# A change to a kernel

A Trainium2 kernel in raw Bass. Each change is traced through the code before it is run; then its result is given, and at the end why.

## The inputs

From the reference program:

~~~python
D_MODEL = 1024
BATCH = 1
SEQ = 256
DEPTH = 2
N_MIXERS = 3
GDN_DK = 128
GDN_DV = 128
GDN_HEADS = D_MODEL // GDN_DK
GDN_CONV = 4
GDN_CHUNK = 64
GDN_QK = GDN_HEADS * GDN_DK
GDN_V = GDN_HEADS * GDN_DV
GDN_IN = 2 * GDN_QK + 2 * GDN_V + 2 * GDN_HEADS
MOBA_DH = 128
MOBA_HEADS = D_MODEL // MOBA_DH
MOBA_BLOCK = 256
MOBA_TOPK = 3
MOBA_QBLOCK = 16
ROPE_THETA = 500000.0
ROPE_DIMS = MOBA_DH // 4
RET_DK = 256
RET_DV = 512
RET_HEADS = D_MODEL // RET_DK
RET_CHUNK = 128
XPOS_BASE = 10000.0
D_FF = ((8 * D_MODEL + 3 * 256 - 1) // (3 * 256)) * 256
DEEPNORM_ALPHA = (2 * DEPTH) ** 0.25
DEEPNORM_BETA = (8 * DEPTH) ** -0.25
LN_EPS = 1e-5
NORM_EPS = 1e-6
NEG_INF = -1e30
F32 = jnp.float32
DEPTH_2 = 1
GRID_W = 64
CTX_LEN = 256
FF_HALF = 2816
F_GROUPS = 4
F_GROUP_DIM = 128
F_WIDTH = F_GROUPS * F_GROUP_DIM
M_HEADS = 4
M_HEAD_DIM = 256
M_WIDTH = M_HEADS * M_HEAD_DIM
CONV_K = 3
CHUNK = 128
N_ADA = 9
EPS = 1e-6
COL_F = 0
COL_Q = COL_F + F_WIDTH
def setup_inputs(seed=0):
    out = dict(first_inputs(seed))
    for name, value in second_inputs(seed + 1).items():
        if name != "x":
            out[name + "_2"] = value
    return out
def setup_inputs(seed=0):
    import zlib
    import numpy as np
    out = dict(_drawn_inputs(seed))
    spreads = {}
    factors = {'a_norm_g': 21.558, 'conv_b_2': 40.029, 'head_g_2': 4.151}
    for name, (base, spread) in spreads.items():
        noise = np.random.default_rng([zlib.crc32(name.encode()), seed]).standard_normal(out[name].shape)
        drawn = base * np.exp(spread * noise) if base else spread * noise
        out[name] = jnp.asarray(drawn.astype(out[name].dtype))
    for name, factor in factors.items():
        out[name] = (out[name] * factor).astype(out[name].dtype)
    return out
~~~

## The kernel

This version passes the check below. Parts that the changes do not touch are left out, as marked.

~~~python
from contextlib import ExitStack
import numpy as np
import concourse.bass as bass
from concourse import mybir
F32 = mybir.dt.float32
F32R = mybir.dt.float32r
ALU = mybir.AluOpType
ACT = mybir.ActivationFunctionType
AX = mybir.AxisListType.X
P = 128
T = 256
TT = T // P
D = 1024
KD = D // P
FF = 2816
KF = FF // P
# ... lines 17 to 21 left out
RING = 3
# ... lines 23 to 50 left out
TABLES = {}
# ... lines 52 to 56 left out
N_TABLE = sum(w for _, w in TABLES.values())
def shape_tables():
# ... lines 59 to 68 left out
    half = 16
# ... lines 70 to 79 left out
    table = np.zeros((P, N_TABLE), np.float32)
# ... lines 81 to 88 left out
    def __init__(self, name, n, kind, src, k=KD, evicted=None, own=None):
        self.name, self.n, self.kind, self.src, self.k = name, n, kind, src, k
        self.evicted, self.own = evicted, own
        self.cut, self.bank, self.last_in, self.before = [0] * n, [0] * n, [None] * n, 0
def walk(q, body, only=None):
# ... lines 94 to 98 left out
def build(nc, A, out):
# ... lines 100 to 106 left out
    ah = sb("ah", [P, KD, T], F32R)
    al = sb("al", [P, KD, T], F32R)
    x0 = sb("x0", [P, TT, D])
    x1 = sb("x1", [P, TT, D])
    gb = sb("gb", [P, 2, D])
    table = sb("table", [P, N_TABLE])
    cols = sb("cols", [P, 4, P])
# ... lines 114 to 130 left out
    xn = at("xn", 66, [P, TT, D])
    tadd = at("tadd", 74, [P, 2, 512])
    ps = [ctx.enter_context(nc.psum_tensor(f"ps{n}", [P, 512], F32)) for n in range(8)]
# ... lines 134 to 142 left out
    def S(name, value=None):
        old, ended = TAKES_OVER.get(name, (name, 0))
        if old not in sems:
            sems[old] = ctx.enter_context(nc.semaphore(old))
        return sems[old] if value is None else (sems[old], value + ended)
# ... lines 148 to 183 left out
    def ada_columns(w):
        v = w.rearrange("(k p) n -> p k n", p=P)
        def src(j, slot):
            dst = raw[:, slot, :].rearrange("p (k n) -> p k n", k=2)
            part, kk = j // 4, j % 4
# ... lines 189 to 192 left out
    segs = {}
    order = [
# ... lines 195 to 222 left out
        segs[q.name] = q
# ... lines 224 to 226 left out
    for c, (q, j) in enumerate(CUTS):
        q.cut[j] = c
# ... lines 229 to 232 left out
        if q.evicted:
# ... lines 234 to 238 left out
            else:
                ring = (ring + 1) % RING
# ... lines 241 to 243 left out
    ADA_IN_FRONT = {("g_out", 3): range(0, 12), ("up0", 2): range(12, 15), ("m_qkv", 2): [15],
                    ("m_out", 3): range(16, 28), ("up1", 2): range(28, 31), ("up1", 4): [31],
# ... lines 246 to 249 left out
    place = {(q.name, j): r for r, (q, j) in enumerate(LOADS)}
    def evicted(name, j):
        q = segs[name]
        return S(q.evicted, q.before + j + 1)
    def bank_free(pe, q, j):
# ... lines 255 to 261 stand in the diff
        return S("used", segs[name].cut[j] + 1)
    def load_stream(sp):
        for r, (q, j) in enumerate(LOADS):
            if r >= RING:
                last, i = LOADS[r - RING]
                if last is ada_w:
                    sp.wait_ge(*S("ada_used", i + 1))
                else:
# ... lines 270 to 275 stand in the diff
        act.wait_ge(*S(f"landed{r % RING}", 32 * (r // RING) + 32))
        wait_from(act, *S("used", c - RING + 1))
        act.copy(whi[:, c % RING, :], raw[:, r % RING, :]).then_inc(S("hi_ready"), 1)
    def cut_lo(dve, c):
# ... lines 280 to 282 left out
        dve.tensor_tensor(wlo[:, c % RING, :], raw[:, r % RING, :], whi[:, c % RING, :].bitcast(F32),
                          ALU.subtract).then_inc(S("lo_ready"), 1)
    def cut_ahead(eng, c):
        if c + RING < len(CUTS):
            if eng is nc.scalar:
                cut_hi(eng, c + RING)
            else:
                cut_lo(eng, c + RING)
    def start_cuts(eng):
        for c in range(RING):
            if eng is nc.scalar:
# ... lines 294 to 296 left out
    def products(pe, out_ap, pairs):
        last = None
        n = len(pairs)
# ... lines 300 to 306 stand in the diff
            slot = c % RING
# ... lines 308 to 329 stand in the diff
            if q.kind == "A2":
                w = [p[:, slot, :].rearrange("p (k n) -> p k n", k=4) for p in (whi, wlo)]
                half, first = j % 2, j - j % 2
                for tt in range(TT):
                    if not half and q.evicted:
# ... lines 335 to 340 stand in the diff
                            last = pe.matmul(ps[q.bank[first + tt]][:, :], x[:, 4 * half + kk, cols_], y[:, kk, :],
                                             start=(half == 0 and kk == 0 and i == 0),
                                             stop=(half == 1 and kk == 3 and i == 2))
                    if tt == 0 and j == q.n - 1 and not q.evicted:
                        last.then_inc(S("tile0"), 1)
                last.then_inc(S("used"), 1)
                more(j)
# ... lines 348 to 351 left out
            if turn and j == 0:
                for kh in range(2):
                    pe.wait_ge(*S("act_lo", 4 * turn + kh + 3))
                    for f in range(2):
                        cols_ = slice(f * P, f * P + P)
# ... lines 357 to 360 left out
                last.then_inc(S("used"), 1)
                more(j)
                return
            for f in range(2):
                pairs = []
                for k in range(q.k):
                    cols_ = slice(f * P, f * P + P)
# ... lines 368 to 374 left out
            last.then_inc(S("used"), 1)
# ... lines 376 to 401 left out
    for g, members in enumerate(groups):
# ... lines 403 to 405 left out
            r += n
    GROUP_ROWS = [sum(n for _, _, n in m) for m in groups]
# ... lines 408 to 416 stand in the diff
                act.dma_start(prow[r:r + n, g, :], src).then_inc(S("params_in"), 16)
        act.dma_start(a_log, A["a_a_log"].broadcast_to([P, 8])).then_inc(S("params_in"), 16)
# ... lines 419 to 424 stand in the diff
    def params_pe(pe):
        pe.wait_ge(*S("tables_in", 16))
        pe.wait_ge(*S("params_in", 16 * N_PARAM_DMA))
        for g in range(4):
            n = GROUP_ROWS[g]
            last = pe.transpose(ps[3][:, g * P:g * P + n], prow[0:n, g, :], ident[0:n, 0:n])
        last.then_inc(S("cols_ps"), 1)
    def params_act(act):
        act.wait_ge(*S("cols_ps", 1))
        for g in range(4):
            n = GROUP_ROWS[g]
            last = act.copy(cols[:, g, 0:n], ps[3][:, g * P:g * P + n])
            last.then_inc(S("cols_ready"), 1)
    TURN_BANK = (4, 4, 4, 4, 0, 0, 0, 4, 4)
    def turn_pe(pe, n, src):
        bank0 = TURN_BANK[n]
        for b in range(4):
            tt, kh = b // 2, b % 2
# ... lines 443 to 449 stand in the diff
            last.then_inc(S("turned"), 1)
    def feat(buf, b):
        tt, kh = b // 2, b % 2
        return buf[:, 4 * kh:4 * kh + 4, tt * P:tt * P + P]
    def turn_act(act, n, last_of=None):
        for b in range(4):
            if n:
                act.wait_ge(*S("shifted", 4 * (n - 1) + b + 1))
                src = turn_buf(n, b)
            else:
                act.wait_ge(*S("turned", b + 1))
                src = bank(4 + b, 4)
            if last_of:
                act.wait_ge(*used(last_of, segs[last_of].n - 1))
            act.copy(feat(ah, b), src).then_inc(S("act_hi"), 1)
# ... lines 465 to 468 left out
    def turn_dve(dve, n, scale=None):
        deep = 4 if n in (1, 2, 3, 8) else 2
        def lo(b):
            dve.wait_ge(*S("act_hi", 4 * n + b + 1))
            dve.tensor_tensor(feat(al, b), turn_buf(n, b) if n else bank(4 + b, 4),
                              feat(ah, b).bitcast(F32), ALU.subtract).then_inc(S("act_lo"), 1)
        if not n:
            for b in range(4):
                lo(b)
            return
        for b in range(4):
            if b >= deep:
                lo(b - deep)
                dve.wait_ge(*S("act_lo", 4 * n + b - deep + 1))
            dve.wait_ge(*S("turned", 4 * n + b + 1))
            g = scale(4 * (b % 2)).unsqueeze(2).to_broadcast([P, 4, P])
            dve.tensor_tensor(turn_buf(n, b), bank(TURN_BANK[n] + b, 4), g, ALU.mult).then_inc(S("scaled"), 1)
        for b in range(4 - deep, 4):
            lo(b)
    def turn_pool(pool, n, shift):
        for b in range(4):
            pool.wait_ge(*S("scaled", 4 * (n - 1) + b + 1))
            v = turn_buf(n, b)
            pool.tensor_tensor(v, v, shift(4 * (b % 2)).unsqueeze(2).to_broadcast([P, 4, P]),
                               ALU.add).then_inc(S("shifted"), 1)
# ... lines 494 to 496 left out
    def ln_sum(dve, n, i, tt, h):
        c = slice(512 * h, 512 * h + 512)
        dve.scalar_tensor_tensor(x0[:, tt, c], x0[:, tt, c], ALPHA, ps[4 + 2 * tt + h][:, :],
                                 ALU.mult, ALU.add).then_inc(S("ln_sum"), 1)
        dve.wait_ge(*S("ln_sum", 4 * n + i + 1))
        dve.bn_stats(bn[:, tt, h, :], x0[:, tt, c]).then_inc(S("ln_stats"), 1)
    def ln_aggr(dve, n, i, tt):
        dve.wait_ge(*S("ln_stats", 4 * n + i))
        dve.bn_aggr(mv[:, tt, :], bn[:, tt, 0:2, :].rearrange("p h s -> p (h s)"))\
# ... lines 506 to 518 stand in the diff
        dve.wait_ge(*used(q.name, 1))
        wait_from(dve, *S("ln_done", 2 * n))
        ln_sum(dve, n, 0, 0, 0)
        ln_sum(dve, n, 1, 1, 0)
        cut_ahead(dve, q.cut[1])
        cut_ahead(dve, q.cut[2])
        if n == 0:
            ada_sum_dve(dve, 2)
        dve.wait_ge(*tile0(q.name))
        ln_sum(dve, n, 2, 0, 1)
        ln_aggr(dve, n, 3, 0)
        dve.wait_ge(*used(q.name, q.n - 1))
        ln_sum(dve, n, 3, 1, 1)
        ln_aggr(dve, n, 4, 1)
    def ln_rows(dve, n, rows_sem="rows_ready"):
        for tt in range(TT):
# ... lines 535 to 538 left out
            dve.tensor_scalar(xn[:, tt, :], x0[:, tt, :], rstd[:, tt:tt + 1], nmr[:, tt:tt + 1],
                              ALU.mult, ALU.add).then_inc(S(rows_sem), 1)
    def ln_pool(pool, n):
        for tt in range(TT):
            pool.wait_ge(*S("ln_aggr", 2 * n + tt + 1))
# ... lines 544 to 550 left out
        for tt in range(TT):
# ... lines 552 to 583 left out
    def ffn_act(act, n, gate=None, up_work=None, down_work=None):
        q = segs[f"up{n}"]
        def hi(j):
            act.wait_ge(*S("hid", j + (KF * n + 1)))
            act.copy(fh[:, j, :], f_act[:, j % RING, :]).then_inc(S("hid_hi"), 1)
        def body(j, c, b):
            act.wait_ge(*S("used", c + 1))
            act.activation(f_sig[:, j % RING, :], ps[b][:, 0:T], ACT.Silu).then_inc(S("silu"), 1)
# ... lines 592 to 605 left out
    def ffn_dve(dve, n, up_work=None, down_work=None):
        q = segs[f"up{n}"]
        def lo(j):
            dve.wait_ge(*S("hid_hi", j + (KF * n + 1)))
            dve.tensor_tensor(fl[:, j, :], f_act[:, j % RING, :],
                              fh[:, j, :].bitcast(F32), ALU.subtract).then_inc(S("hid_lo"), 1)
        def body(j, c, b):
            dve.wait_ge(*S("silu", j + (KF * n + 1)))
            wait_from(dve, *S("hid_lo", j + (KF * n - RING + 1)))
# ... lines 615 to 675 left out
    def gates_pe(pe, n, out_bank):
        pe.wait_ge(*S("gates_cut", min(2 * n + 2, 4)))
        if n == 1:
            pe.wait_ge(*S("gate_row", 4))
        if n == 2:
            pe.wait_ge(*S("k_tok", 4))
        for tt in range(TT):
            pairs = []
            c = slice(tt * P, tt * P + P)
            for k in range(KD):
                pairs += [(ah[:, k, c], swh[:, k, :]), (ah[:, k, c], swl[:, k, :]),
                          (al[:, k, c], swh[:, k, :])]
            last = products(pe, ps[out_bank][:, 16 * tt:16 * tt + 16], pairs)
# ... lines 689 to 696 stand in the diff
                for tt in range(TT):
                    pe.matmul(ps[7][:, 128 + 16 * tt:136 + 16 * tt], tab("uf"), g_g[:, tt, :],
                              start=True, stop=True)
# ... lines 700 to 702 left out
                pe.wait_ge(*S("cols_ready", 4))
            if 2 <= j < 10:
                pe.wait_ge(*S("squares", j - 1))
                for f in (2 * j - 4, 2 * j - 3):
                    for tt in range(TT):
# ... lines 708 to 712 left out
    def gdn_gates_act(act):
        act.wait_ge(*S("params_in", 16 * N_PARAM_DMA))
        act.activation(g_ea, a_log, ACT.Exp).then_inc(S("exp_a"), 1)
        act.wait_ge(*S("ba", 2))
        act.activation(bexp, ba[:, :, 0:8], ACT.Exp, scale=-1.0).then_inc(S("exp_b"), 1)
        act.activation(g_exp, g_exp, ACT.Exp, scale=-1.0).then_inc(S("exp_s"), 1)
        act.wait_ge(*S("exp_b", 1))
        act.activation(lnb, bexp, ACT.Ln, bias=1.0).then_inc(S("ln_b"), 1)
        act.wait_ge(*S("exp_s", 1))
        act.activation(g_ln, g_exp, ACT.Ln, bias=1.0).then_inc(S("ln_s"), 1)
    def gdn_gates_dve(dve):
        dve.wait_ge(*S("tables_in", 16))
        dve.tensor_copy(identr[:, :], ident).then_inc(S("masks"), 1)
        dve.tensor_scalar(negr[:, :], tab("uf"), -1.0, float(2 ** 100), ALU.add, ALU.mult)\
           .then_inc(S("masks"), 1)
        dve.wait_ge(*S("gates_ps", 1))
        dve.tensor_copy(ba, ps[7][:, 0:32].rearrange("p (t c) -> p t c", t=2)).then_inc(S("ba"), 1)
        dve.wait_ge(*S("ba", 1))
        dve.wait_ge(*S("params_in", 16 * N_PARAM_DMA))
        dve.tensor_tensor(ba[:, :, 8:16], ba[:, :, 8:16],
                          dt_bias.unsqueeze(1).to_broadcast([P, 2, 8]), ALU.add).then_inc(S("soft"), 1)
        dve.wait_ge(*S("soft", 1))
        dve.tensor_scalar(g_max, ba[:, :, 8:16], 0.0, None, ALU.max).then_inc(S("soft"), 1)
        dve.tensor_scalar(g_exp, ba[:, :, 8:16], -1.0, None, ALU.mult).then_inc(S("soft"), 1)
        dve.wait_ge(*S("soft", 3))
        dve.tensor_tensor(g_exp, g_exp, ba[:, :, 8:16], ALU.max).then_inc(S("ba"), 1)
        dve.wait_ge(*S("exp_b", 1))
        dve.tensor_scalar(beta, bexp, 1.0, None, ALU.add).then_inc(S("soft"), 1)
        dve.wait_ge(*S("soft", 4))
        dve.reciprocal(beta, beta).then_inc(S("beta"), 1)
        dve.wait_ge(*S("ln_b", 1))
        dve.tensor_scalar(lnb, lnb, 104.0, None, ALU.min).then_inc(S("soft"), 1)
        dve.wait_ge(*S("ln_s", 1))
        dve.tensor_tensor(g_ln, g_ln, g_max, ALU.add).then_inc(S("soft"), 1)
        dve.wait_ge(*S("soft", 6))
        dve.wait_ge(*S("exp_a", 1))
        dve.scalar_tensor_tensor(g_g, g_ln, -1.0, g_ea.unsqueeze(1).to_broadcast([P, 2, 8]),
# ... lines 750 to 755 stand in the diff
            act.activation(qkv[:, 2 * j:2 * j + 2, :].rearrange("p a t -> p (a t)"),
                           conv_y[:, j % RING, :], ACT.Silu).then_inc(S("conv"), 1)
        def body(j, c, b):
            act.wait_ge(*S("used", c + 1))
            wait_from(act, *S("conv", j - RING + 1))
            for f in range(2):
                act.activation(conv_y[:, j % RING, T * f:T * f + T], ps[b][:, T * f:T * f + T], ACT.Copy,
                               scale=col("a_conv", j * 2 + (3 * 24 + f))).then_inc(S("tap3"), 1)
# ... lines 764 to 769 stand in the diff
        def body_z(j, c, b):
            act.wait_ge(*S("used", c + 1))
            act.activation(gz[:, 2 * j:2 * j + 2, :].rearrange("p a t -> p (a t)"), ps[b][:, :],
                           ACT.Silu).then_inc(S("taken_a"), 1)
            cut_ahead(act, c)
# ... lines 775 to 780 left out
    def gdn_in_dve(dve):
        q = segs["g_qkv"]
        def body(j, c, b):
            for s in (1, 2, 3):
                for f in range(2):
                    y = conv_y[:, j % RING, T * f + s:T * f + T]
# ... lines 787 to 789 left out
                        dve.wait_ge(*S("taps", j * 5 + (2 * (s - 2) + f + 1)))
                    done = "taken_d" if (s, f) == (3, 1) else "taps"
                    dve.scalar_tensor_tensor(y, ps[b][:, T * f:T * f + T - s],
# ... lines 793 to 798 stand in the diff
                   .then_inc(S("cum"), 1)
        walk(q, body)
        dve.wait_ge(*S("norms_ps", 8))
        sums = ps[3][:, 64:96].rearrange("p (t c) -> p t c", t=2)
        dve.tensor_scalar(g_norm[:, :, 0:8], sums[:, :, 0:8], EPS, float(P), ALU.add, ALU.mult)\
           .then_inc(S("norms"), 1)
        dve.tensor_scalar(g_norm[:, :, 8:16], sums[:, :, 8:16], EPS, None, ALU.add).then_inc(S("norms"), 1)
        def body_z(j, c, b):
            cut_ahead(dve, c)
# ... lines 808 to 810 left out
    def gdn_logs_dve(dve):
# ... lines 812 to 814 left out
        dve.scalar_tensor_tensor(log_q, g_norm[:, :, 0:8], -0.5, cum, ALU.mult, ALU.add).then_inc(S("logs"), 1)
        dve.scalar_tensor_tensor(log_b, g_norm[:, :, 8:16], -0.5, cum, ALU.mult, ALU.add).then_inc(S("logs"), 1)
# ... lines 817 to 820 left out
        dve.tensor_tensor(kscale[:, 0, :], log_k[:, 0, :], total[:, 0, :], ALU.add).then_inc(S("logs"), 1)
# ... lines 822 to 833 left out
        tt, g = n // 2, n % 2
# ... lines 835 to 875 left out
        tt, g = n // 2, n % 2
# ... lines 877 to 889 left out
        tt, g = n // 2, n % 2
# ... lines 891 to 911 left out
        tt, g = n // 2, n % 2
# ... lines 913 to 1078 left out
    def norm_pool(pool, n):
        r = g_rn[:, n // 2, HG * (n % 2):HG * (n % 2) + HG]
        pool.wait_ge(*S("osum", n + 1))
        pool.tensor_scalar(r, r, 1.0 / P, EPS, ALU.mult, ALU.add).then_inc(S("omean"), 1)
# ... lines 1083 to 1085 left out
        tt, g = n // 2, n % 2
# ... lines 1087 to 1090 left out
        tt, g = n // 2, n % 2
# ... lines 1092 to 1103 left out
    def split_act(act, n):
        act.wait_ge(*S("gated", n + 1))
        act.copy(split_of(ah, n), gated(n)).then_inc(S("g_hi"), 1)
    def split_dve(dve, n):
        dve.wait_ge(*S("g_hi", n + 1))
        dve.tensor_tensor(split_of(al, n), gated(n), split_of(ah, n).bitcast(F32),
                          ALU.subtract).then_inc(S("g_lo"), 1)
# ... lines 1111 to 1160 left out
        for tt in range(TT):
# ... lines 1162 to 1191 left out
        for tt in range(TT):
# ... lines 1193 to 1224 left out
        for tt in range(TT):
# ... lines 1226 to 1245 left out
    def att_in_pe(pe):
        def more(j):
# ... lines 1248 to 1250 left out
    def att_in_act(act):
        q = segs["m_qkv"]
        def body(j, c, b):
            if j % 2:
                act.wait_ge(*S("used", c + 1))
# ... lines 1256 to 1266 left out
        for tt in range(TT):
# ... lines 1268 to 1280 left out
    def att_pe(pe):
# ... lines 1282 to 1295 left out
        def scores(h):
            if h == 0:
                pe.wait_ge(*S("qkt", 8))
            wait_from(pe, *S("scored", h - 1))
# ... lines 1300 to 1303 left out
        def turned(h):
            pe.wait_ge(*S("probs", h + 1))
            wait_from(pe, *S("pt", h - 1))
# ... lines 1307 to 1310 left out
        def values(h):
            pe.wait_ge(*S("pt", h + 1))
# ... lines 1313 to 1315 left out
            c = slice(h * P, h * P + P)
            pt = a_pt[:, h % 2, :]
            pe.matmul(b[:, 0:P], a_v[:, 0, c], pt[:, 0:P], start=True, stop=True)
            pe.matmul(b[:, P:T], a_v[:, 0, c], pt[:, P:2 * P], start=True, stop=False)
            pe.matmul(b[:, P:T], a_v[:, 1, c], pt[:, 2 * P:3 * P], start=False, stop=True)\
# ... lines 1321 to 1323 left out
        for h in range(8):
# ... lines 1325 to 1327 left out
                ada_chunk_pe(pe, 22 + h)
            if h in (1, 4):
# ... lines 1330 to 1335 stand in the diff
            tt, g = n // 4, n % 4
            act.wait_ge(*S("qkt_ps", n + 1))
            act.copy(a_t[:, HG * g:HG * g + HG, tt * P:tt * P + P], bank(ATT_BANKS[n % 4], HG))\
               .then_inc(S("qkt"), 1)
        def out_parts(h):
            act.wait_ge(*S("att_o", h + 1))
            wait_from(act, *S("o_lo", h - 1))
            act.copy(a_o[:, h % 2, :], ps[h % 2][:, 0:T]).then_inc(S("o_copy"), 1)
            act.wait_ge(*S("o_copy", h + 1))
            act.copy(ah[:, h, :], a_o[:, h % 2, :]).then_inc(S("o_hi"), 1)
        def exps(h):
            act.wait_ge(*S("row_max", h + 1))
            for tt, c in ((0, slice(0, P)), (1, slice(P, 384))):
# ... lines 1349 to 1352 left out
        for h in range(8):
# ... lines 1354 to 1357 left out
            act.copy(a_pt[:, h % 2, :], ps[6 + h % 2][:, 0:384]).then_inc(S("pt"), 1)
# ... lines 1359 to 1363 left out
    def att_dve(dve):
        def maxima(h):
# ... lines 1366 to 1368 left out
            dve.scalar_tensor_tensor(s, ps[4 + h % 2][:, 0:384], A_SCALE, tab("causal"),
                                     ALU.mult, ALU.add).then_inc(S("scored"), 1)
            dve.wait_ge(*S("scored", h + 1))
# ... lines 1372 to 1398 left out
    def lo_part(dve, h):
        dve.wait_ge(*S("o_hi", h + 1))
        dve.tensor_tensor(al[:, h, :], a_o[:, h % 2, :], ah[:, h, :].bitcast(F32), ALU.subtract)\
           .then_inc(S("o_lo"), 1)
# ... lines 1403 to 1416 left out
    def ada_chunk_pe(pe, j):
        part, kk = j // 4, j % 4
        r = place["ada", j]
        pe.wait_ge(*S(f"landed{r % RING}", 32 * (r // RING) + 32))
# ... lines 1421 to 1444 left out
    def ada_cols_pe(pe, part):
        pe.wait_ge(*S("ada_row", part + 1))
        for f in range(2):
            last = pe.transpose(ada_bank(part)[:, 256 + f * P:256 + f * P + P], ada_row(part)[:, f * P:f * P + P], ident)
        last.then_inc(S("ada_cols"), 1)
    def ada_take_pe(pe, todo):
        for kind, i in todo:
# ... lines 1452 to 1457 left out
    def silu_c_act(act, n):
        act.wait_ge(*S("cols_ready", 4))
        act.wait_ge(*S("silu_zero", n + 1))
        for w, name in enumerate(("c", "c_ctx")):
            act.activation(silu_c(3 * n)[:, :, w], col(name, 0, 8), ACT.Silu).then_inc(S("silu_c"), 1)
# ... lines 1463 to 1473 left out
    def mods_dve(dve):
        dve.wait_ge(*S("ada", ADA_PARTS))
        for i, (w, scale, _, g) in enumerate(MODS):
            dve.scalar_tensor_tensor(mod_g[:, i, :], ada[:, 8 * scale:8 * scale + 8, w], 1.0,
                                     col("norm_g", 8 * g, 8), ALU.add, ALU.mult).then_inc(S("mods"), 1)
# ... lines 1479 to 1481 left out
    def ones_pool(pool):
        pool.wait_ge(*used("down3", segs["down3"].n - 1))
# ... lines 1484 to 1513 left out
    def gate_rows_act(act, n, h):
# ... lines 1515 to 1517 left out
        wait_from(act, *S("res_scaled", 4 * n))
        act.copy(gb[:, 0, 512 * h:512 * h + 512], ps[3][:, :]).then_inc(S("gate_row"), 1)
    res_ss = sm(4).rearrange("p (t h) -> p t h", t=2)
    res_rn, rms_ss = sm(2), sm(2)
    def res_square(act, tt, h):
# ... lines 1523 to 1534 stand in the diff
        res_square(act, 0, 0)
        res_square(act, 1, 0)
        cut_ahead(act, q.cut[1])
        cut_ahead(act, q.cut[2])
        act.wait_ge(*tile0(q.name))
        res_square(act, 0, 1)
        act.wait_ge(*used(q.name, q.n - 1))
        res_square(act, 1, 1)
    def res_pool(pool, n, x=None):
        for tt in range(TT):
            r = res_rn[:, tt:tt + 1]
            pool.wait_ge(*S("res_sq", 4 * n + (4 if tt else 3 if n == 2 else 2)))
            pool.tensor_tensor(r, res_ss[:, tt, 0:1], res_ss[:, tt, 1:2], ALU.add).then_inc(S("res_a"), 1)
            pool.wait_ge(*S("res_a", 4 * n + 2 * tt + 1))
            pool.tensor_scalar(r, r, 1.0 / D, EPS, ALU.mult, ALU.add).then_inc(S("res_a"), 1)
            pool.wait_ge(*S("res_a", 4 * n + 2 * tt + 2))
            pool.tensor_tensor(r, r, half_neg[:, 0:1], ALU.pow).then_inc(S("res_rn"), 1)
        if x is not None:
            for tt in range(TT):
                pool.wait_ge(*S("res_scaled", 4 * n + 2 * tt + 2))
                pool.tensor_tensor(x[:, tt, :], x[:, tt, :], xn[:, tt, :], ALU.add).then_inc(S("res"), 1)
    def res_dve(dve, n, x=None):
        dve.wait_ge(*S("gate_row", 2 * n + 2))
        for tt in range(TT):
            dve.wait_ge(*S("res_rn", 2 * n + tt + 1))
            for h in range(2):
# ... lines 1561 to 1567 stand in the diff
        if n == 0:
            act.wait_ge(*S("ln_done", 6))
            act.wait_ge(*S("turned", 16))
        for tt in range(TT):
            act.wait_ge(*S(sem, count + step * tt))
            act.activation(xn[:, tt, :], x[:, tt, :], ACT.Square, accum_out=rms_ss[:, tt:tt + 1])\
               .then_inc(S("rms_sq"), 1)
    def rms_pool(pool, n):
        for tt in range(TT):
            c = rms_ss[:, tt:tt + 1]
            pool.wait_ge(*S("rms_sq", 2 * n + tt + 1))
            pool.tensor_scalar(c, c, 1.0 / D, EPS, ALU.mult, ALU.add).then_inc(S("rms_mean"), 1)
# ... lines 1580 to 1582 left out
        for tt in range(TT):
# ... lines 1584 to 1616 left out
    def conv_act(act, name, dst, more=lambda j: None):
# ... lines 1618 to 1623 left out
        for j in range(q.n):
            c = q.cut[j]
            slot, b = j % RING, q.bank[j]
            act.wait_ge(*S("used", c + 1))
            wait_from(act, *S("taps3", 6 * (4 * n + j - RING) + 6))
# ... lines 1629 to 1637 left out
    def conv_dve(dve, name, more=lambda j: None):
        q, n = segs[name], CONVS[name]
        for j in range(q.n):
# ... lines 1641 to 1644 left out
            wait_from(dve, *S("conv3", 4 * n + j - RING + 1))
# ... lines 1646 to 1648 left out
            for f in range(2):
                dve.tensor_scalar(y[f], x[f], col("conv_w", 16 + k + f), col("conv_b", k + f),
                                  ALU.mult, ALU.add).then_inc(S("taps3"), 1)
            for f in range(2):
                dve.wait_ge(*S("taps3", i0 + f + 1))
                dve.scalar_tensor_tensor(y[f][:, 1:T], x[f][:, 0:T - 1], col("conv_w", k + f),
                                         y[f][:, 1:T], ALU.mult, ALU.add).then_inc(S("taps3"), 1)
            for f in range(2):
                dve.wait_ge(*S("taps3", i0 + f + 3))
                dve.scalar_tensor_tensor(y[f][:, 0:T - 1], x[f][:, 1:T], col("conv_w", 32 + k + f),
                                         y[f][:, 0:T - 1], ALU.mult, ALU.add).then_inc(S("taps3"), 1)
            cut_ahead(dve, c)
            more(j)
    def values_dve(dve, name):
        q = segs[name]
        dve.wait_ge(*S("vrow_in", 16))
        for j in range(q.n):
            c = q.cut[j]
            if j % 2:
                dve.wait_ge(*S("used", c + 1))
                row = gb[:, 1, 512 * (j // 2):512 * (j // 2) + 512].rearrange("p (a b) -> p a b", a=2)
                for tt in range(TT):
                    dve.tensor_tensor(v_aug[:, tt, j - 1:j + 1, 0:MD], bank(q.bank[j - 1 + tt], 2), row,
                                      ALU.add).then_inc(S("taken_d"), 1)
            cut_ahead(dve, c)
    def m_gates_dve(dve, n):
# ... lines 1675 to 1686 left out
        dve.tensor_tensor(m_sp, m_sp, m_mx, ALU.add).then_inc(S("m_soft"), 1)
# ... lines 1688 to 1817 left out
        tt = tile_of(d, p)
# ... lines 1819 to 1824 left out
        for kk in range(2):
# ... lines 1826 to 1830 left out
        tt = tile_of(d, p)
# ... lines 1832 to 1840 left out
        for kk in range(2):
# ... lines 1842 to 1850 left out
        tt = tile_of(d, p)
# ... lines 1852 to 1898 left out
        tt = tile_of(d, p)
# ... lines 1900 to 1912 left out
    def pass_dve(dve, s):
        d, p = PASSES[s]
        tt = tile_of(d, p)
# ... lines 1916 to 1926 left out
        for h in range(NH):
# ... lines 1928 to 1931 left out
            dve.tensor_tensor(nq, nq, ps[1][:, 0:W1], ALU.add).then_inc(S("num"), 1)
# ... lines 1933 to 1967 left out
    def lat_in_act(act, name, j):
        dst = xft if name == "l_f" else sig_o
        c, b = segs[name].cut[j], segs[name].bank[j]
        act.wait_ge(*S("used", c + 1))
# ... lines 1972 to 1975 left out
    def gates_act(act):
# ... lines 1977 to 1979 left out
        for j in range(q.n):
            c = q.cut[j]
            act.wait_ge(*S("used", c + 1))
# ... lines 1983 to 1987 left out
    def head_norm_pool(pool):
# ... lines 1989 to 1994 left out
        pool.tensor_scalar(h_rn, h_rn, 1.0 / MD, EPS, ALU.mult, ALU.add).then_inc(S("hmean"), 1)
# ... lines 1996 to 2009 left out
    def merge_pe(pe):
        pe.wait_ge(*S("tok_in", 16))
        pe.wait_ge(*evicted("l_br", 7))
        for half in range(2):
# ... lines 2014 to 2022 left out
            pe.wait_ge(*S("zf", 2 * half + 2))
            if half:
                pe.wait_ge(*S("yf_lo", 1))
            for g in range(2):
                o = ps[2][:, g * T:g * T + T]
                for i, (cs, tt) in enumerate([(0, 0), (0, 1), (1, 0), (1, 1)]):
# ... lines 2029 to 2038 left out
            last.then_inc(S("hm_ps"), 1)
        pe.wait_ge(*S("yf_lo", 2))
# ... lines 2041 to 2048 stand in the diff
                act.wait_ge(*S("zf_ps", 2 * half + tt + 1))
                wait_from(act, *S("yf_ps", half))
                act.copy(zf[:, tt, :, :].rearrange("p a b -> p (a b)"), ps[tt][:, :])\
                   .then_inc(S("zf"), 1)
            act.wait_ge(*S("yf_ps", half + 1))
            act.copy(yfh[:, 2 * half:2 * half + 2, :], bank(2, 2)).then_inc(S("yf"), 1)
# ... lines 2055 to 2059 left out
        for j in range(q.n):
            c = q.cut[j]
# ... lines 2062 to 2071 left out
    def merge_dve(dve):
        for half in range(2):
            dve.wait_ge(*S("yf", half + 1))
# ... lines 2075 to 2093 left out
        for j in range(q.n):
            c = q.cut[j]
            dve.wait_ge(*S("used", c + 1))
            dve.tensor_tensor(y_four[:, 2 * j:2 * j + 2, :], bank(q.bank[j], 2),
                              sig_b[:, 2 * j:2 * j + 2, :], ALU.mult).then_inc(S("taken_d"), 1)
            cut_ahead(dve, c)
        q = segs["mproj"]
        for j in range(q.n):
            c = q.cut[j]
            y = sig_b[:, 8 + 2 * j:10 + 2 * j, :]
            dve.wait_ge(*S("used", c + 1))
# ... lines 2105 to 2114 stand in the diff
    def scale_of(name, i):
        return lambda k: col(name, i + k, 4)
    def skip_cuts(eng, name, only=None):
        q = segs[name]
        walk(q, lambda j, c, b: cut_ahead(eng, c), only)
    @block.sync
    def _(sp):
# ... lines 2122 to 2133 stand in the diff
        ada_chunk_pe(pe, 14)
        ffn_pe(pe, 0, turn=1)
        ada_chunk_pe(pe, 15)
        turn_pe(pe, 2, xn)
        ada_cols_pe(pe, 3)
# ... lines 2139 to 2145 stand in the diff
        ada_chunk_pe(pe, 30)
        ffn_pe(pe, 1, down_turn=4, turn=3, up_work=UP1_ADA)
        pe.wait_ge(*S("act_lo", 20))
# ... lines 2149 to 2152 left out
        gates_pe(pe, 1, 3)
        stream_pe(pe, "c_k", ah, al)
        pe.wait_ge(*S("m_gate", 1))
        stream_pe(pe, "c_v", ah, al)
        pe.wait_ge(*S("res_scaled", 8))
        turn_pe(pe, 7, xn)
# ... lines 2159 to 2168 left out
        stream_pe(pe, "l_q", ah, al)
        m_rows_pe(pe, 1)
        stream_pe(pe, "l_f", ah, al, only=[0])
        k_tok_pe(pe, 1)
        stream_pe(pe, "l_f", ah, al, only=[1])
# ... lines 2174 to 2179 left out
        stream_pe(pe, "l_br", ah, al)
        merge_pe(pe)
        turn_pe(pe, 8, xn)
# ... lines 2183 to 2195 stand in the diff
        silu_c_act(act, 1)
        ln_rows_load(act, 0, A["ln1_g"][0:1], A["ln1_b"][0:1])
        turn_act(act, 1, "g_out")
        cut_ahead(act, segs["g_out"].cut[3])
# ... lines 2200 to 2202 left out
        turn_act(act, 2, "up0")
# ... lines 2204 to 2206 left out
        skip_cuts(act, "m_out", range(3))
        turn_act(act, 3, "m_out")
        cut_ahead(act, segs["m_out"].cut[3])
# ... lines 2210 to 2243 left out
        cut_ahead(act, segs["l_f"].cut[0])
        k_tok_act(act, 1)
        lat_in_act(act, "l_f", 1)
        cut_ahead(act, segs["l_f"].cut[1])
# ... lines 2248 to 2254 left out
        rms_act(act, 4, x0, "res", 5)
        turn_act(act, 8, "w_out")
        cut_ahead(act, segs["w_out"].cut[3])
# ... lines 2258 to 2272 stand in the diff
        ln_rows(dve, 0)
        turn_dve(dve, 1, scale_of("ln1_g", 0))
        cut_ahead(dve, segs["g_out"].cut[3])
# ... lines 2276 to 2278 left out
        turn_dve(dve, 2, scale_of("ln2_g", 0))
        ada_sum_dve(dve, 3)
        cut_ahead(dve, segs["down0"].cut[KF // 2 - 1])
        att_in_dve(dve)
        att_dve(dve)
        ln_sums_of_out(dve, 2, segs["m_out"])
        ln_rows(dve, 2)
        turn_dve(dve, 3, scale_of("ln1_g", 8))
# ... lines 2287 to 2372 left out
def kernel(**inputs):
    import concourse.bacc as bacc
    from concourse.bass_utils import run_bass_kernel_spmd
    table, tok = shape_tables()
# ... lines 2377 to 2379 left out
    A = {name: nc.dram_tensor("in_" + name, v.shape, F32, kind="ExternalInput").ap()
         for name, v in arrays.items()}
# ... lines 2382 to 2385 left out
~~~

## The check

Each version is built for the chip and then run in the instruction-level simulator with its race detector on. The run must end, and the outputs must be finite and agree with the reference within bounds. A version can fail by a data race, a semaphore race, a deadlock, NaN or inf, wrong values, a read of memory that it has not written, or a refusal by the build. The simulator fills memory that was never written with NaN and refuses most reads of bytes that still belong to an earlier tile.

## Change 1, to the kernel above

~~~diff
--- before.py
+++ after.py
@@ -255,7 +255,12 @@
         if q.last_in[j]:
             before, i = q.last_in[j]
             pe.wait_ge(*evicted(before.name, i))
-    STAY = [q.name for q in order if not q.evicted]
+    STAY = [q.name for q in order if not q.evicted and q.kind == "A2"]
+    DOWNS = [q.name for q in order if q.kind == "W2"]
+    def quarter(name, i):
+        if i == 3:
+            return used(name, segs[name].n - 1)
+        return S("quarter", 3 * DOWNS.index(name) + i + 1)
     def tile0(name):
         return S("tile0", STAY.index(name) + 1)
     def used(name, j):
@@ -270,6 +275,8 @@
                     sp.wait_ge(*S("lo_ready", last.cut[i] + 1))
             for dst, src in q.src(j, r % RING):
                 sp.dma_start(dst, src).then_inc(S(f"landed{r % RING}"), 16)
+            if r == RING - 1:
+                load_params(sp)
     def cut_hi(act, c):
         q, j = CUTS[c]
         r = place[q.name, j]
@@ -300,7 +307,7 @@
         for i, (a, b) in enumerate(pairs):
             last = pe.matmul(out_ap, a, b, start=(i == 0), stop=(i == n - 1))
         return last
-    def stream_pe(pe, name, xh, xl, more=lambda j: None, turn=None, only=None):
+    def stream_pe(pe, name, xh, xl, more=lambda j: None, turn=None, only=None, ready=lambda j, tt: None):
         q = segs[name]
         def body(j, c, b):
             pe.wait_ge(*S("lo_ready", c + 1))
@@ -308,22 +315,20 @@
             if q.kind == "W2":
                 w = [p[:, slot, :].rearrange("p (k n) -> p k n", k=2) for p in (whi, wlo)]
                 if j < q.n - 1:
-                    parts = [(kk, tt) for kk in range(2) for tt in range(TT)]
+                    parts = [(kk, tt, h) for kk in range(2) for tt in range(TT) for h in range(2)]
                 else:
-                    parts = [(kk, tt) for tt in range(TT) for kk in range(2)]
-                for kk, tt in parts:
+                    parts = [(kk, tt, h) for tt in range(TT) for h in range(2) for kk in range(2)]
+                for kk, tt, h in parts:
                     k = 2 * j + kk
-                    if tt == 0:
+                    if tt == h == 0:
                         pe.wait_ge(*S("hid_lo", KF * int(name[4:]) + k + 1))
                     cols_ = slice(tt * P, tt * P + P)
-                    for h in range(2):
-                        n = slice(512 * h, 512 * h + 512)
-                        for i, (x, y) in enumerate([(xh, w[0]), (xh, w[1]), (xl, w[0])]):
-                            last = pe.matmul(ps[4 + 2 * tt + h][:, :], x[:, k, cols_], y[:, kk, n],
-                                             start=(k == 0 and i == 0),
-                                             stop=(k == KF - 1 and i == 2))
-                    if j == q.n - 1 and (kk, tt) == (1, 0):
-                        last.then_inc(S("tile0"), 1)
+                    n = slice(512 * h, 512 * h + 512)
+                    for i, (x, y) in enumerate([(xh, w[0]), (xh, w[1]), (xl, w[0])]):
+                        last = pe.matmul(ps[4 + 2 * tt + h][:, :], x[:, k, cols_], y[:, kk, n],
+                                         start=(k == 0 and i == 0), stop=(k == KF - 1 and i == 2))
+                    if j == q.n - 1 and kk == 1 and 2 * tt + h < 3:
+                        last.then_inc(S("quarter"), 1)
                 last.then_inc(S("used"), 1)
                 more(j)
                 return
@@ -335,6 +340,7 @@
                         bank_free(pe, q, first + tt)
                     if turn and j < 2:
                         pe.wait_ge(*S("act_lo", 4 * turn + 2 * tt + half + 1))
+                    ready(j, tt)
                     cols_ = slice(tt * P, tt * P + P)
                     for kk in range(4):
                         for i, (x, y) in enumerate([(xh, w[0]), (xh, w[1]), (xl, w[0])]):
@@ -408,9 +414,11 @@
     def col(name, i=0, n=1):
         g, r, _ = where[name]
         return cols[:, g, bass.ds(i + r, n)]
+    def load_first(act):
+        act.dma_start(table[:, 0:P], A["table"][:, 0:P]).then_inc(S("ident_in"), 16)
+        for tt in range(TT):
+            act.dma_start(x0[:, tt, :], A["x"][0, tt * P:tt * P + P, :]).then_inc(S(f"x_in{tt}"), 16)
     def load_params(act):
-        act.dma_start(table[:, :], A["table"]).then_inc(S("tables_in"), 16)
-        act.dma_start(x0[:, :, :], A["x"][0].rearrange("(t p) d -> p t d", p=P)).then_inc(S("x_in"), 16)
         for g, members in enumerate(groups):
             for name, src, n in members:
                 r = where[name][1]
@@ -419,6 +427,7 @@
         act.dma_start(dt_bias, A["a_dt_bias"].broadcast_to([P, 8])).then_inc(S("params_in"), 16)
         act.dma_start(gate_bias, A["b_in_2"][:, COL_GATES:COL_BR].broadcast_to([P, 16]))\
            .then_inc(S("params_in"), 16)
+        act.dma_start(table[:, P:N_TABLE], A["table"][:, P:N_TABLE]).then_inc(S("tables_in"), 16)
     N_PARAM_DMA = sum(len(m) for m in groups) + 3
     def setup_pool(pool):
         pool.memset(half_neg, -0.5).then_inc(S("powers"), 1)
@@ -443,7 +452,8 @@
             if n:
                 pe.wait_ge(*S("rows_ready", 2 * (n - 1) + tt + 1))
             else:
-                pe.wait_ge(*S("x_in", 16))
+                pe.wait_ge(*S("ident_in", 16))
+                pe.wait_ge(*S(f"x_in{tt}", 16))
             for k in range(4):
                 last = pe.transpose(ps[bank0 + b][:, k * P:k * P + P],
                                     src[:, tt, (4 * kh + k) * P:(4 * kh + k + 1) * P], ident)
@@ -506,13 +516,11 @@
            .then_inc(S("ln_aggr"), 1)
     def ln_sums_of_down(dve, n, q):
         wait_from(dve, *S("ln_done", 2 * n))
-        dve.wait_ge(*tile0(q.name))
-        ln_sum(dve, n, 0, 0, 0)
-        ln_sum(dve, n, 1, 0, 1)
-        ln_aggr(dve, n, 2, 0)
-        dve.wait_ge(*used(q.name, q.n - 1))
-        ln_sum(dve, n, 2, 1, 0)
-        ln_sum(dve, n, 3, 1, 1)
+        for i in range(4):
+            dve.wait_ge(*quarter(q.name, i))
+            ln_sum(dve, n, i, i // 2, i % 2)
+            if i == 1:
+                ln_aggr(dve, n, 2, 0)
         ln_aggr(dve, n, 4, 1)
     def ln_sums_of_out(dve, n, q):
         cut_ahead(dve, q.cut[0])
@@ -689,8 +697,10 @@
         last.then_inc(S("gates_ps"), 1)
     def gdn_in_pe(pe):
         pe.wait_ge(*S("act_lo", 4))
-        gates_pe(pe, 0, 7)
         def more(j):
+            if j == 0:
+                params_pe(pe)
+                gates_pe(pe, 0, 7)
             if j == 2:
                 pe.wait_ge(*S("g", 1))
                 pe.wait_ge(*S("ba", 1))
@@ -750,6 +760,7 @@
                                  ALU.mult, ALU.mult).then_inc(S("g"), 1)
     def gdn_in_act(act):
         q = segs["g_qkv"]
+        act.wait_ge(*S("cols_ready", 4))
         def silu(j):
             act.wait_ge(*S("taps", j * 5 + 5))
             act.wait_ge(*evicted("g_qkv", j))
@@ -764,6 +775,9 @@
             if j:
                 silu(j - 1)
             cut_ahead(act, c)
+            if j == 0:
+                gdn_gates_act(act)
+                silu_c_act(act, 0)
         walk(q, body)
         silu(q.n - 1)
         q = segs["g_z"]
@@ -793,6 +807,8 @@
                                              col("a_conv", j * 2 + ((3 - s) * 24 + f)), y,
                                              ALU.mult, ALU.add).then_inc(S(done), 1)
             cut_ahead(dve, c)
+            if j == 0:
+                gdn_gates_dve(dve)
             if j == 5:
                 dve.wait_ge(*S("cum_ps", 1))
                 dve.tensor_copy(g_cum, ps[7][:, 128:160].rearrange("p (t c) -> p t c", t=2))\
@@ -1330,6 +1346,10 @@
                 ada_cols_pe(pe, 4 + h // 3)
             if h == 7:
                 ada_cols_pe(pe, 6)
+                pe.wait_ge(*S("scored", 7))
+                pe.wait_ge(*S("pt", 7))
+                pe.wait_ge(*S("o_lo", 4))
+                stream_pe(pe, "m_out", ah, al, only=[0])
             values(h)
     def att_act(act):
         for n in range(8):
@@ -1523,12 +1543,9 @@
         act.activation(xn[:, tt, 512 * h:512 * h + 512], ffn_banks(tt, h), ACT.Square,
                        accum_out=res_ss[:, tt, h:h + 1]).then_inc(S("res_sq"), 1)
     def res_act(act, q):
-        act.wait_ge(*tile0(q.name))
-        res_square(act, 0, 0)
-        res_square(act, 0, 1)
-        act.wait_ge(*used(q.name, q.n - 1))
-        res_square(act, 1, 0)
-        res_square(act, 1, 1)
+        for i in range(4):
+            act.wait_ge(*quarter(q.name, i))
+            res_square(act, i // 2, i % 2)
     def res_out_act(act, q):
         cut_ahead(act, q.cut[0])
         act.wait_ge(*used(q.name, 1))
@@ -1561,7 +1578,13 @@
                 dve.scalar_tensor_tensor(xn[:, tt, 512 * h:512 * h + 512], ffn_banks(tt, h),
                                          res_rn[:, tt:tt + 1], gb[:, 0, 512 * h:512 * h + 512],
                                          ALU.mult, ALU.mult).then_inc(S("res_scaled"), 1)
-            if x is not None:
+            if n == 3:
+                for h in range(2):
+                    dve.wait_ge(*S("res_scaled", 4 * n + 2 * tt + h + 1))
+                    half = slice(512 * h, 512 * h + 512)
+                    dve.tensor_tensor(x[:, tt, half], x[:, tt, half], xn[:, tt, half], ALU.add)\
+                       .then_inc(S("res_half"), 1)
+            elif x is not None:
                 dve.wait_ge(*S("res_scaled", 4 * n + 2 * tt + 2))
                 dve.tensor_tensor(x[:, tt, :], x[:, tt, :], xn[:, tt, :], ALU.add).then_inc(S("res"), 1)
     def rms_act(act, n, x, sem, count, step=1):
@@ -2041,8 +2064,8 @@
         stream_pe(pe, "four", yfh, yfl)
         pe.wait_ge(*S("hm_lo", 4))
         stream_pe(pe, "mproj", hmh, hml, lambda j: gate_rows_pe(pe, 2, j - 2) if j >= 2 else None)
-        pe.wait_ge(*S("y_lo", 4))
-        stream_pe(pe, "w_out", ah, al)
+        stream_pe(pe, "w_out", ah, al,
+                  ready=lambda j, tt: pe.wait_ge(*S("y_lo", 2 * j + 2)) if j < 2 else None)
     def merge_act(act):
         for half in range(2):
             for tt in range(TT):
@@ -2105,10 +2128,12 @@
             dve.tensor_tensor(y, bank(q.bank[j], 2), y, ALU.mult).then_inc(S("taken_d"), 1)
             dve.wait_ge(*evicted("mproj", j))
             dve.tensor_tensor(y, y, y_four[:, 2 * j:2 * j + 2, :], ALU.add).then_inc(S("y_sum"), 1)
-            cut_ahead(dve, c)
+            if j < 3:
+                cut_ahead(dve, c)
             dve.wait_ge(*S("y_hi", j + 1))
             dve.tensor_tensor(al[:, 2 * j:2 * j + 2, :], y, ah[:, 2 * j:2 * j + 2, :].bitcast(F32),
                               ALU.subtract).then_inc(S("y_lo"), 1)
+        cut_ahead(dve, q.cut[3])
         for j in range(3):
             cut_ahead(dve, segs["w_out"].cut[j])
     block = ctx.enter_context(nc.Block())
@@ -2122,12 +2147,11 @@
         load_stream(sp)
     @block.tensor
     def _(pe):
-        params_pe(pe)
         turn_pe(pe, 0, x0)
         gdn_in_pe(pe)
         gdn_pe(pe)
-        pe.wait_ge(*S("g_lo", 4))
-        stream_pe(pe, "g_out", ah, al, lambda j: ada_cols_pe(pe, 2) if j == 1 else None)
+        stream_pe(pe, "g_out", ah, al, lambda j: ada_cols_pe(pe, 2) if j == 1 else None,
+                  ready=lambda j, tt: pe.wait_ge(*S("g_lo", 2 * tt + j + 1)) if j < 2 else None)
         ada_chunk_pe(pe, 12)
         ada_chunk_pe(pe, 13)
         turn_pe(pe, 1, xn)
@@ -2139,7 +2163,7 @@
         att_in_pe(pe)
         att_pe(pe)
         pe.wait_ge(*S("o_lo", 8))
-        stream_pe(pe, "m_out", ah, al)
+        stream_pe(pe, "m_out", ah, al, only=[1, 2, 3])
         ada_chunk_pe(pe, 28)
         ada_chunk_pe(pe, 29)
         turn_pe(pe, 3, xn)
@@ -2183,13 +2207,11 @@
         ffn_pe(pe, 4, gate=3, turn=8)
     @block.scalar
     def _(act):
-        load_params(act)
+        load_first(act)
         small_weight_load(act, 0, A["a_w_in"][0], 4096)
+        turn_act(act, 0)
         start_cuts(act)
         params_act(act)
-        turn_act(act, 0)
-        gdn_gates_act(act)
-        silu_c_act(act, 0)
         gdn_in_act(act)
         gdn_act(act)
         skip_cuts(act, "g_out", range(3))
@@ -2258,15 +2280,16 @@
         ffn_act(act, 4, gate=3)
         res_act(act, segs["down4"])
         for tt in range(TT):
-            act.wait_ge(*S("res", 7 + tt))
-            act.dma_start(out[tt * P:tt * P + P, :], x0[:, tt, :]).then_inc(S("out_done"), 16)
-        act.wait_ge(*S("out_done", 32))
+            for h in range(2):
+                act.wait_ge(*S("res_half", 2 * tt + h + 1))
+                half = slice(512 * h, 512 * h + 512)
+                act.dma_start(out[tt * P:tt * P + P, half], x0[:, tt, half]).then_inc(S("out_done"), 16)
+        act.wait_ge(*S("out_done", 64))
     @block.vector
     def _(dve):
+        turn_dve(dve, 0)
         start_cuts(dve)
-        turn_dve(dve, 0)
         small_weight_cut(dve, 0)
-        gdn_gates_dve(dve)
         gdn_in_dve(dve)
         gdn_dve(dve)
         ln_sums_of_out(dve, 0, segs["g_out"])
~~~

### Trace

1. The hunks in order.
 - `STAY`, `DOWNS`, `quarter`: `tile0` is renumbered over A2 segments, and the new semaphore `quarter` serves W2 segments.
 - `load_stream`: SP calls `load_params` after load 2.
 - `stream_pe`: the W2 order becomes (kk, tt, h) with `quarter` increments on banks 4..6; A2 gains `ready`.
 - `load_first`, `load_params`: the table is cut at column P; semaphores are `ident_in`, `x_in0`, `x_in1`, `tables_in`.
 - `turn_pe` waits on the new names.
 - `ln_sums_of_down` and `res_act` go by quarters.
 - `gdn_in_*`: `params_pe`, `gates_pe`, both gate routines and `silu_c_act` move to trip j=0; banks 3 and 7.
 - `att_pe`: `m_out` trip 0 runs before `values(7)`.
 - `res_dve` n=3: halves and `res_half`; output goes out in four DMAs.
 - `merge_pe`, `merge_dve`: `w_out` starts at `y_lo` 2; one cut moves after the loop.
 - Engine blocks: `turn_*(0)` before `start_cuts`; `g_out` waits per piece of `g_lo`; `m_out` continues with `only=[1, 2, 3]`.

2. W2 accumulation. KF=22 gives 11 pieces of two k. Trip j=0 starts with parts (0,0,0),(0,0,1),(0,1,0),(0,1,1); each bank 4+2tt+h meets k==0, i==0 first and has its own `start`. Middle trips only accumulate. On j=10 the order is tt, h, kk: bank 4 takes k=20 and 21, then bank 5, 6, 7. `stop` is k==21, i==2, and `last` at kk==1 is that matmul. The `hid_lo` wait stands under `tt == h == 0`, true for (0,0,0) and (1,0,0), so both k values are awaited before bank 4's last products; banks 5..7 come later on PE. This closes.

3. Quarter counts. Each down segment increments three times, on 2*tt+h = 0, 1, 2. `quarter(name, i)` waits for 3*index+i+1; i==3 uses `used`, incremented on the last matmul. Increments sit on the matmuls, and the Trainium skill states that matmuls complete in program order. A reader of bank 4 overlaps PE writes in bank 5, a different bank, so no PSUM collision follows. `ln_sums_of_down` runs `ln_aggr(n, 2, 0)` after i==1, when `ln_stats` can reach 4n+2. `res_act` keeps square order (0,0),(0,1),(1,0),(1,1), matching `res_pool`'s count of 2 for tt=0. The shown `tile0` callers left are A2 ones.

4. Does moving `load_params` to SP stall? At r=0..2 no wait applies (`if r >= RING`), so the parameter DMAs are issued without dependence. The count is the members plus `a_log`, `dt_bias`, `gate_bias`, agreeing with `+ 3`. Plain loads from SP are HWDGE and legal.

5. Does `gdn_gates_dve` read `ident` under the wrong semaphore? It waits only for `tables_in`, which now covers columns P onwards. DVE first ran `turn_dve(dve, 0)`, waiting for `act_hi`; ACT's copy waited for `turned`; PE's transpose waited for `ident_in`. The chain orders the load before DVE's read. PE itself waited in `turn_pe` before `params_pe`. That `ident` is columns 0:P rests on the left-out `TABLES`; the names and width agree. The x0 halves: b=0,1 wait `x_in0`, b=2,3 wait `x_in1`.

6. Start-up order, for a cycle. ACT: `turn_act`, `start_cuts`, `params_act` (waits `cols_ps`). PE: turns, waits `act_lo` 4, runs g_qkv j=0 on `lo_ready` 1, increments `used`, then `params_pe`. `lo_ready` 1 comes from DVE's `start_cuts`, fed by ACT's `start_cuts`, both ahead of the waits. `gates_pe` wants `gates_cut` 2 from `small_weight_cut(dve, 0)`, ahead of `gdn_in_dve`. ACT then gets `cols_ready` 4, does body 0 and `cut_ahead(act, 0)`, then gates. DVE does taps 0 and `cut_ahead(dve, 0)`, whose `hi_ready` precedes ACT's gate waits. Inside the gates: DVE reaches `ba` 2, ACT gives exp_b, exp_s, ln_b, ln_s, and DVE ends with `g`. PE's j=2 waits for `g`; it already has lo_ready 1..3. No cycle.

7. Column reads. ACT's `scale=col("a_conv", ...)` follows the added `cols_ready` 4. DVE's taps use `y`, written by ACT's `tap3`; the exact wait is in left-out lines 787-789, but the accumulation on `y` requires it, and it follows `cols_ready` on ACT. `params_pe` writes bank 3 and the norms use bank 3 later, behind `pe.wait_ge(*S("cols_ready", 4))`. `gates_pe` writes bank 7 after `act_lo` 4, so turn 0's readers are done. Whether g_qkv's first bank could be 3 or 7 is decided in left-out lines; the cum matmul already shares bank 7 with the stream running. Where `prow` lies, now living longer, is also left out.

8. `m_out` trip 0 at h==7. `ln_sums_of_out` reads pieces 0 and 1 as banks 4 and 6, so trip 0 writes those. Scores use `ps[4 + h % 2]`: bank 4 last held h=6, read up to `scored` 7. Transposes use `ps[6 + h % 2]`: bank 6 last held h=6, copied at `pt` 7. Both are awaited. h=7 is in banks 5 and 7, `values(7)` in bank 1. The operand is `x[:, 4*0+kk]`, heads 0..3; `o_lo` 4 covers al and, through `o_hi`, ah. Heads 4..7 are other bytes. The weights: the last three m_qkv cuts, by `c + RING`, cut m_out 0..2 before attention. `att_o` 4 precedes on PE, so `o_lo` 4 can arrive. The remaining trips 1..3 wait for `o_lo` 8. This closes.

9. `g_out` pieces. j=0 reads half 0, which is split n=2tt, wait 2tt+1; j=1 reads n=2tt+1, wait 2tt+2. Both equal 2tt+j+1. Question: is bank 4 still read by gdn for n=1..3 when j=0, tt=0 starts after `g_lo` 1? The old wait for 4 settled that for every bank. The banks of the gdn tail are left out, so no printed line shows a conflict or excludes one.

10. `w_out` pieces. j=0 needs features 0..3, mproj 0 and 1: `y_lo` 2. j=1 needs `y_lo` 4. Does mproj 2 or 3 still occupy bank 4 or 6? Non-A2 evicted segments without `own` take a rotating `ring` of RING=3 banks, and merge's printed work stands in banks 0..2, while `gate_rows` stand in `ps[3]`; w_out uses 4..7. The assignment line itself is left out. The deferred `cut_ahead(dve, q.cut[3])` supplies w_out 2; w_out 0 and 1 come from mproj cuts 1 and 2. PE's j=1 waits for `y_lo` 4, which DVE gives before that cut. No cycle.

11. Output. For n==3, `res_scaled` 12+2tt+h+1 guards each add, DVE increments `res_half` 1..4, and each DMA waits for 2tt+h+1. Four DMAs give 64. `res` values 7 and 8 had their printed wait replaced; `rms_act` uses 5 and 6. The call that passes x0 is left out.

12. Weighing. No certain fault appears. The riskiest visible access is `m_out` trip 0 writing banks 4 and 6, closed by `pe.wait_ge(*S("scored", 7))` and `pe.wait_ge(*S("pt", 7))`. The open risks are the g_out bank 4 write against the unseen gdn tail (a race) and `prow`'s placement, with unseen semaphore sharing in `TAKES_OVER`. The forecast is a pass.

Verdict before the run: it passes the check (chance of passing: 77 in 100).

### Result

The version passed the check. It also gave the right result on a Trainium2 chip.

## Why change 1 passed

A near version failed with a data race:

~~~text
RaceCondition: Single-core race (core 0)
READ(cols) without proper synchronization with prior op WRITE(cols) which is Activation instruction #12, but this READ is only synchronized with Activation instructions through #9.
Prior Instruction I-13325 : ACT TensorCopy wait:S[cols_ps]>=1 out=[dt.float32@cols_set:[[512, 128], [1, 113]]] in=[dt.float32@ps3_set:[[512, 128], [1, 113]]]  update:S[cols_ready]++1
Current Instruction I-13330 : ACT Activation wait:S[used]>=1 out=[dt.float32@conv_y_60_set:[[1536, 128], [1, 256]]] in=[dt.float32@ps0_set:[[512, 128], [1, 256]], 0, dt.float32@cols_set+72:[[512, 128], [1, 1]], 0] func=ActivationFunctionType.Copy  update:S[tap3]++1
~~~

From that version to this one:

~~~diff
--- before.py
+++ after.py
@@ -761,4 +761,5 @@
     def gdn_in_act(act):
         q = segs["g_qkv"]
+        act.wait_ge(*S("cols_ready", 4))
         def silu(j):
             act.wait_ge(*S("taps", j * 5 + 5))
~~~

The change could most easily have broken at the first read of `cols` on ScalarE. Before it, `silu_c_act(act, 0)` stood ahead of `gdn_in_act`, and its `act.wait_ge(*S("cols_ready", 4))` also ordered the conv columns. The change moves that call to the end of trip j=0, behind the reads `scale=col("a_conv", j * 2 + (3 * 24 + f))`. The added `act.wait_ge(*S("cols_ready", 4))` at the head of `gdn_in_act` restores the order; four copies in `params_act` each add one.

The near version differs by that line alone. Its message names the pair: I-13325, the copy into `cols` with `update:S[cols_ready]++1`, and I-13330, the `tap3` activation reading `cols_set+72` (j=0, f=0: 3·24) with only `wait:S[used]>=1`. The reader was ordered through Activation instruction #9; the writer is #12.

The rule comes from the message and the code's own waits: off TensorE, program order on one engine does not order a read after a write. The Trainium skill's VectorE page reports stale same-engine reads without a semaphore, including a ScalarE accumulator output used as the next `scale`. Whether the near version reads stale columns on a chip is not run.

The trace in hindsight. The forecast was right. Step 7 decided it: "ACT's `scale=col("a_conv", ...)` follows the added `cols_ready` 4", the line whose absence makes the near version race. 

Among the steps resting on left-out lines: 5 (that `ident` is columns 0:P), 7 (the DVE wait on `tap3`, the g_qkv banks, `prow`), 9 (banks of the gdn tail), 10 (bank assignment) and 11 (the call that passes x0). Step 8 closes banks 4 and 6 without the left-out `ada_bank`. The pass settles for the simulator that none of these gives a race or a stale read in this build. The correct chip result is separate evidence. Step 12 names the `m_out` banks as the riskiest access; the near run shows one at `cols`.

To carry over. When a change moves a routine later on the same engine, list the waits it carried and check each later same-engine read that relied on them, here `cols_ready` inside `silu_c_act`.
